# A change to a kernel

A Trainium2 kernel in raw Bass. Each change is traced through the code before it is run; then its result is given, and at the end why.

## The inputs

From the reference program:

~~~python
D_MODEL = 1024
BATCH = 1
SEQ = 256
DEPTH = 2
H_A = 8
DH_A = 128
D_CQ = 256
ROT_A = DH_A // 4
H_IDX = 8
D_IDX = 64
ROT_IDX = D_IDX // 4
TOPK_MAX = 256
Q_BLOCK = 128
ROPE_THETA = 500000.0
MAX_POS_OFFSET = 1024
N_R = 64
H_R = D_MODEL // N_R
D_R = H_R * N_R
LORA_W = 64
LORA_A = 64
LORA_V = 32
LORA_G = 128
GN_EPS = 64e-5
D_FF = ((8 * D_MODEL // 3 + 127) // 128) * 128
CONV_W = 3
LN_EPS = 1e-5
ATT_SIZES = (D_CQ, DH_A, DH_A, D_IDX, H_IDX)
RWKV_SIZES = (D_R, D_R, D_R, LORA_W, LORA_A, LORA_G)
N_ATT = sum(ATT_SIZES)
N_GATE = 2 * D_MODEL
N_RWKV = sum(RWKV_SIZES)
N_IN0 = N_ATT + N_GATE + N_RWKV
N_IN = N_IN0 + LORA_V
kernel_name = 'hybrid_dsa_rwkv7_deepnorm_trunk'
~~~

The reference program's inputs, by name, type and shape:

~~~text
x: float32 [1, 256, 1024]
positions: int32 [1, 256]
w_in0: float32 [1024, 5960]
w_in_rest: float32 [1, 1024, 5992]
b_gate: float32 [2, 2048]
g_cq: float32 [2, 256]
w_uq: float32 [2, 256, 1024]
w_iq: float32 [2, 256, 512]
g_ik: float32 [2, 64]
b_ik: float32 [2, 64]
w_oa: float32 [2, 1024, 1024]
mu_rwkv: float32 [2, 3328]
mu_vres: float32 [1, 32]
w0: float32 [2, 1024]
w2: float32 [2, 64, 1024]
a0: float32 [2, 1024]
a2: float32 [2, 64, 1024]
v0: float32 [1, 1024]
v2: float32 [1, 32, 1024]
g2: float32 [2, 128, 1024]
k_k: float32 [2, 1024]
k_a: float32 [2, 1024]
r_k: float32 [2, 16, 64]
g_lnx: float32 [2, 1024]
b_lnx: float32 [2, 1024]
w_ob: float32 [2, 1024, 1024]
w_out: float32 [2, 1024, 1024]
ln1_g: float32 [2, 1024]
ln1_b: float32 [2, 1024]
w_up: float32 [2, 1024, 5632]
conv_w: float32 [2, 3, 2816]
conv_b: float32 [2, 2816]
w_down: float32 [2, 2816, 1024]
ln2_g: float32 [2, 1024]
ln2_b: float32 [2, 1024]
~~~

## The kernel

This version passes the check below. Parts that the changes do not touch are left out, as marked.

~~~python
import math
from contextlib import ExitStack
import numpy as np
# ... lines 4 to 9 stand in the diff
ACT = mybir.ActivationFunctionType
AX = mybir.AxisListType.X
P = 128
D = 1024
T = 256
DEPTH = 2
TT = T // P
KB = D // P
ALPHA = (2 * DEPTH) ** 0.25
H_A, DH_A, D_CQ, ROT_A = 8, 128, 256, 32
# ... lines 20 to 25 left out
D_FF = ((8 * D // 3 + 127) // 128) * 128
FB = D_FF // P
N_ATT = D_CQ + 2 * DH_A + D_IDX + H_IDX
N_GATE = 2 * D
# ... lines 30 to 34 left out
CH = 64
NCH = T // CH
GROUPS = 4
GB = KB // GROUPS
NU = GB * NCH
NEG = -1e30
TAKEN = -3e38
RING = 4
def stream_order(layer):
# ... lines 44 to 50 left out
    s += [("oa", i) for i in range(KB)] + [("ob", i) for i in range(KB)] + [("out", i) for i in range(KB)]
    for i in range(FB):
        s += [("up", i), ("up", FB + i)]
    s += [("down", i) for i in range(FB)]
    return s
def rkv_slots(g):
# ... lines 57 to 62 stand in the diff
NCPAR = sum(w for _, w in CPAR)
DPAR = [("omu", 27), ("hw0", 8), ("ha0", 8), ("hv0", 8), ("hgate", 16), ("hka", 8), ("omhka", 8)]
DPAR_AT = {n: sum(w for _, w in DPAR[:i]) for i, (n, _) in enumerate(DPAR)}
# ... lines 66 to 71 left out
class Steps:
    def __init__(self, sem, names):
        self.sem, self.names, self.value, self.next = sem, names, {}, 0
# ... lines 75 to 77 left out
    def __call__(self, r, name):
        return self.sem, self.value[r, name]
    def inc(self, r, name):
        self.next += 1
        assert self.value[r, name] == self.next, (r, name, self.value[r, name], self.next)
        return self.sem, 1
def trunk(nc, x_in, pos_in, stream, lora_in, cpar_in, rpar_in, const_in, masks_in, out):
    ctx = ExitStack()
# ... lines 86 to 91 stand in the diff
        def bank(n):
            return ps[:, n, :]
        def units(n):
            return ps[:, n:n + 2, :].rearrange("p k (u s) -> p (k u) s", s=P)
        def unit64(n):
            return ps[:, n, :].rearrange("p (u s) -> p u s", s=CH)
        def tok(n):
# ... lines 99 to 108 stand in the diff
        lora = sb("lora", [P, 3, T])
        cpar = sb("cpar", [P, DEPTH, NCPAR])
        dpar = sb("dpar", [P, NDPAR])
        const = sb("const", [P, NCONST])
        masks = sb("masks", [P, 2, LEVELS, CH], U32)
# ... lines 114 to 126 left out
        pT = scratch[:, 768:1536].rearrange("p (a n) -> p a n", a=2)
        sines = sb("sines", [P, 2, TT, NFR])
        ang = sb("ang", [P, 3, TT, NFR])
# ... lines 130 to 151 stand in the diff
        pend = sb("pend", [P, 2, GB, NCH])
        yt = sb("yt", [P, NU, CH])
        sq = W
        bv = sb("bv", [P, GB, T])
        ssm, rn, rnT = sb("ssm", [P, 8]), sb("rn", [P, 8]), sb("rnT", [8, P])
# ... lines 157 to 165 stand in the diff
        def by_unit(t):
            return t.rearrange("p b (c s) -> p (b c) s", s=CH)
        def vs(r):
            g = r % GROUPS
            return v_first[:, GB * g:GB * g + GB, :] if r < GROUPS else vs_own[:, :, :]
# ... lines 171 to 183 left out
        landed = [sem(f"slot{i}_landed") for i in range(RING)]
        slot_used = sem("slot_used")
        inputs_in = sem("inputs_in")
        lora_landed = sem("lora_landed")
        rows_landed = sem("rows_landed")
        stored = sem("stored")
        zeroed = sem("zeroed")
        tables_dve = sem("tables_dve")
        kid_half = sem("kid_half")
        tables = sem("tables")
        def used(l, kind, i):
            return slot_used, SLOT_AT[l, kind, i] + 1
        def pair_slots(n):
            kind, i = n
            return {"lora": [("lora", 0), ("lora", 1)], "vres": [("vres", 0)],
                    "rkv": [("rkv", 8 * (i % 3) + GB * (i // 3) + b) for b in range(GB)],
                    "gate": [("gate", 2 * i), ("gate", 2 * i + 1)],
                    "oa": [("oa", 2 * i), ("oa", 2 * i + 1)], "ob": [("ob", 2 * i), ("ob", 2 * i + 1)],
                    "up": [("up", i), ("up", FB + i)]}[kind]
        pairs = []
        for l in L2:
            seen = []
            for s in stream_order(l):
                kind, i = s
                n = {"lora": ("lora", 0), "vres": ("vres", 0), "rkv": ("rkv", i % 8 // 2 * 3 + i // 8),
                     "gate": ("gate", i // 2), "oa": ("oa", i // 2), "ob": ("ob", i // 2),
                     "up": ("up", i % FB)}.get(kind)
                if n and n not in seen:
                    seen.append(n)
            pairs += [(l, n) for n in seen]
        pair_at = {n: d for d, n in enumerate(pairs)}
        def pair_done(l, n):
# ... lines 216 to 232 stand in the diff
        dve_x = by_layer("dve_x", [f"mix{i}" for i in range(4)]
                         + sum([[f"{w}add", f"{w}st", f"{w}mv", f"{w}c", f"{w}n"] for w in "AB"], []))
        act_lora = by_layer("act_lora", ["tanh"])
        pool_x = by_layer("pool_x", ["Aeps", "A", "Beps", "B"])
        pe_att = by_layer("pe_att", ["cqT", "kT", "qiT", "qT"] + [f"s{i}" for i in range(6)]
# ... lines 238 to 249 left out
        pe_prep = Steps(sem("pe_prep"), [["zw", "za"] + (["zv"] if r >= GROUPS else []) + ["ss", "rnT", "rnx"]
                                         for r in range(R)])
        act_prep = Steps(sem("act_prep"), [["kk2", "thw", "tha", "P", "Pp", "iP", "kt"]
                                           + (["thv"] if r >= GROUPS else []) for r in range(R)])
        dve_prep = Steps(sem("dve_prep"), [["s", "cum", "cp", "pend", "ss", "rnT"]
# ... lines 255 to 269 left out
        dve_y = by_round("dve_y", ["m", "m2", "yc", "v8", "yr", "yb1", "yb"])
# ... lines 271 to 274 left out
        def _(sp):
            sp.dma_start(x_tok[:, :, :], x_in.rearrange("(a p) d -> p a d", p=P)).then_inc(inputs_in, 16)
            sp.dma_start(const[:, :], const_in).then_inc(inputs_in, 16)
            for n in range(RING):
                sp.dma_start(ring[:, n, :], stream[n]).then_inc(landed[n], 16)
# ... lines 280 to 293 stand in the diff
        @block.gpsimd
        def _(pool):
            def zero_bd(l):
# ... lines 297 to 303 stand in the diff
                for t in again:
                    last = pool.memset(t[:, :, :], 0.0)
                last.then_inc(zeroed, 1)
# ... lines 307 to 314 left out
            def norm_rows(l, w):
# ... lines 316 to 318 left out
                else:
                    pool.wait_ge(*dve_x(l, "An"))
# ... lines 321 to 324 left out
            def norm_rsqrt(l, w):
                pool.wait_ge(*dve_x(l, f"{w}mv"))
# ... lines 327 to 338 left out
            for l in L2:
# ... lines 340 to 348 left out
                pool.tensor_tensor(small[:, 8:12], small[:, 4:8], half[:, 0:4], ALU.pow
                                   ).then_inc(*pool_att.inc(l, "rs"))
                head_norm(GROUPS * l)
                for g in range(GROUPS):
                    r = GROUPS * l + g
                    pool.wait_ge(*dve_prep(r, "arc"))
# ... lines 355 to 358 left out
                    for name, dst, j, h in steps:
                        pool.tensor_copy(dst[q64(h), :, q64(h)], arc[q64(h), :, j, :]).then_inc(*pool_bd.inc(r, name))
# ... lines 361 to 363 left out
                    pool.wait_ge(*dve_y(r, "v8"))
# ... lines 365 to 374 left out
        def _(pe):
            def slot(l, kind, i):
                n = SLOT_AT[l, kind, i]
                pe.wait_ge(landed[n % RING], 16 * (n // RING + 1))
                return ring[:, n % RING, :]
            def pair_pieces(l, n, rhs):
                d = pair_at[l, n]
                dst = tok(d % 2)
                def piece(b, name, k0):
                    if b == 0 and k0 == 0 and d >= 2:
                        pe.wait_ge(*pair_free(*pairs[d - 2]))
                    w = slot(l, *name)
                    for kb in range(k0, k0 + 4):
                        mm = pe.matmul(dst[:, b, :], w[:, kb * P:kb * P + P], rhs[:, kb, :],
                                       start=(kb == 0), stop=(kb == KB - 1))
                    if k0:
                        mm.then_inc(slot_used, 1)
                return [lambda b=b, name=name, k0=k0: piece(b, name, k0)
                        for b, name in enumerate(pair_slots(n)) for k0 in (0, 4)]
# ... lines 394 to 403 stand in the diff
                                              x_tok[:, t, (2 * i + b) * P:(2 * i + b + 1) * P], ident)
                    mm.then_inc(*pe_x.inc(l, f"{w}{i}"))
            def prep_1(r):
                l, g = divmod(r, GROUPS)
                if g == 0:
                    pe.wait_ge(*act_lora(l, "tanh"))
# ... lines 410 to 421 left out
            def prep_2(r):
# ... lines 423 to 430 left out
                pe.wait_ge(*act_prep(r, "tha"))
# ... lines 432 to 437 left out
            def prep_3(r):
                pe.wait_ge(*pool_prep(r, "rn"))
                pe.transpose(bank(7)[0:8, 128:256], rn[:, :], ident).then_inc(*pe_prep.inc(r, "rnT"))
# ... lines 441 to 449 left out
            def y_back(r):
                pe.wait_ge(*dve_y(r, "yr"))
                if (r + 1) % GROUPS:
                    pe.wait_ge(*dve_prep(r + 1, "kkn"))
# ... lines 454 to 592 left out
            for l in L2:
# ... lines 594 to 597 left out
                for c in range(5):
                    w = slot(l, "att", c)
                    n = min(P, N_ATT - c * P)
                    for t in range(TT):
                        dst = bank(2 + t)[:, c * P:c * P + n] if c < 4 else bank(4)[:, t * P:t * P + n]
# ... lines 603 to 635 left out
                mm.then_inc(slot_used, 1)
                for j in range(2):
# ... lines 638 to 644 left out
                    mm.then_inc(slot_used, 1)
# ... lines 646 to 665 left out
                r0 = GROUPS * l
                for p in (prep_1, prep_2, prep_3, prep_4):
                    p(r0)
                for g in range(GROUPS):
# ... lines 670 to 675 left out
                    gate = sum([pair_pieces(l, ("gate", 2 * g + i), xT) for i in range(2)], [])
# ... lines 677 to 683 left out
                    gaps[11].append(lambda: att_values(l, g))
                    def fill(n):
                        for p in gaps[n]:
# ... lines 687 to 714 stand in the diff
                act.wait_ge(*pair_done(l, n))
                src = tok(pair_at[l, n] % 2)
                for b, m in enumerate(blocks):
                    last = act.activation(dst[:, b, :], src[:, b, :], ACT.Identity, scale=dp("omu", m))
                last.then_inc(*act_dense.inc(l, n))
            def rkv(l, g, t):
# ... lines 721 to 724 left out
                dst = [rs[:, :, :], ks[:, :, :], vs(r)][t]
                shift_scaled(l, ("rkv", 3 * g + t), dst, [8 * t + GB * g + b for b in range(GB)])
            def gate(l, i):
                act.wait_ge(*pair_done(l, ("gate", i)))
                src = tok(pair_at[l, ("gate", i)] % 2)
                for b in range(2):
                    last = act.activation(gates[:, 2 * i + b, :], src[:, b, :], ACT.Tanh, scale=0.5,
                                          bias=dp("hgate", 2 * i + b))
                last.then_inc(*act_dense.inc(l, ("gate", i)))
# ... lines 734 to 740 stand in the diff
                if r:
                    act.wait_ge(*pe_wkv(r - 1, "bonus"))
                for b in range(GB):
                    last = act.activation(tmp[:, b, :], ks[:, b, :], ACT.Square, scale=cp(l, "k_k", GB * g + b))
                last.then_inc(*act_prep.inc(r, "kk2"))
            def prep_tanh(r, what, bias, dst, src):
                g = r % GROUPS
                act.wait_ge(*pe_prep(r, {"thw": "zw", "tha": "za", "thv": "zv"}[what]))
# ... lines 749 to 751 left out
            def prep_exp(r):
                g = r % GROUPS
                act.wait_ge(*dve_prep(r, "cp"))
                act.activation(flat(dA), flat(dB), ACT.Exp, scale=-DECAY).then_inc(*act_prep.inc(r, "P"))
                act.activation(flat(dC), flat(dC), ACT.Exp, scale=-DECAY).then_inc(*act_prep.inc(r, "Pp"))
                act.activation(flat(dB), flat(dB), ACT.Exp, scale=DECAY).then_inc(*act_prep.inc(r, "iP"))
                act.wait_ge(*pe_prep(r, "ss"))
                act.wait_ge(*act_prep(r, "tha"))
# ... lines 760 to 777 left out
            def att_pT(l, g):
                act.wait_ge(*pe_att(l, f"pT{g}"))
                act.copy(pT, ps[:, 6:8, 0:384]).then_inc(*act_att.inc(l, f"pT{g}"))
            def att_o(l, g):
                act.wait_ge(*pe_att(l, f"o{g}"))
                act.copy(oT[:, 2 * g:2 * g + 2, :], tok(6)).then_inc(*act_att.inc(l, f"o{g}"))
            def levels(r, lev):
                act.wait_ge(*pe_wkv(r, f"W{lev}"))
# ... lines 786 to 788 left out
                act.copy(W_bd[q64(0), :, q64(0)], unit64(2)[q64(0)]).then_inc(*act_wkv.inc(r, f"W{lev}"))
# ... lines 790 to 796 left out
            for l in L2:
                r0 = GROUPS * l
                xT_out(l, "T")
                act.wait_ge(*used(l, "att", 4))
# ... lines 801 to 845 left out
                for i in range(6):
# ... lines 847 to 849 left out
                    act.activation(rel[:, i % 2, :], bank(2 + i % 2), ACT.Relu).then_inc(*act_att.inc(l, f"s{i}"))
# ... lines 851 to 856 left out
                for g in range(GROUPS):
# ... lines 858 to 864 left out
                    act.copy(X[:, :, :], stack.unsqueeze(1).broadcast_to([P, NU, CH])).then_inc(*act_wkv.inc(r, "reset"))
                    act.wait_ge(*(dve_prep(r, "v") if l else dve_dense(l, ("rkv", 3 * g + 2))))
# ... lines 867 to 870 left out
                    act.copy(Vc[:, :, :], unit64(7)).then_inc(*act_wkv.inc(r, "Vc"))
# ... lines 872 to 882 left out
                    if g:
                        act.wait_ge(*dve_y(r - 1, "yb"))
                    act.copy(gT[:, :, :], tok(7)).then_inc(*act_wkv.inc(r, "g"))
# ... lines 886 to 908 left out
                    if nxt and l:
                        prep_tanh(r + 1, "thv", "hv0", kkn, 6)
                    z_out(r, 2)
                    z_out(r, 3)
                    gate(l, 2 * g + 1)
                    act.wait_ge(*pe_wkv(r, f"y{NCH - 1}"))
# ... lines 915 to 922 stand in the diff
                    n = ("up", i)
# ... lines 924 to 934 stand in the diff
                dve.wait_ge(*act_dense(l, n))
                src = tok(pair_at[l, n] % 2)
                for b, m in enumerate(blocks):
                    last = dve.scalar_tensor_tensor(out=dst[:, b, 1:T], in0=src[:, b, 0:T - 1], scalar=cp(l, "mu", m),
                                                    in1=dst[:, b, 1:T], op0=ALU.mult, op1=ALU.add)
                last.then_inc(*dve_dense.inc(l, n))
            def rkv(l, g, t):
                dst = [rs[:, :, :], ks[:, :, :], vs(GROUPS * l + g)][t]
# ... lines 943 to 957 left out
            def prep_decay(r):
# ... lines 959 to 961 left out
                dve.tensor_scalar(flat(dA), flat(dA), 0.5, 0.5, ALU.mult, ALU.add).then_inc(*dve_prep.inc(r, "s"))
                dve.wait_ge(*dve_prep(r, "s"))
                dve.tensor_tensor_scan(flat(dB), C["scan"], flat(dA), 0.0, ALU.mult, ALU.add).then_inc(*dve_prep.inc(r, "cum"))
                dve.wait_ge(*dve_prep(r, "cum"))
                dve.tensor_tensor(flat(dC), flat(dB), flat(dA), ALU.subtract).then_inc(*dve_prep.inc(r, "cp"))
            def prep_sum(r):
                dve.wait_ge(*act_prep(r, "P"))
                dve.tensor_copy(pend[:, r % 2, :, :], dA[:, :, CH - 1::CH]).then_inc(*dve_prep.inc(r, "pend"))
                dve.wait_ge(*pe_prep(r, "ss"))
                dve.tensor_scalar(ssm[:, :], bank(7)[:, 0:8], 1e-24, None, ALU.max).then_inc(*dve_prep.inc(r, "ss"))
            def prep_rn(r):
                dve.wait_ge(*pe_prep(r, "rnT"))
                dve.tensor_copy(rnT[:, :], bank(7)[0:8, 128:256]).then_inc(*dve_prep.inc(r, "rnT"))
# ... lines 975 to 991 left out
            def prep_rest(r):
# ... lines 993 to 997 left out
                last.then_inc(*dve_prep.inc(r, "kkn"))
                dve.wait_ge(*act_prep(r, "kt"))
                dve.wait_ge(*dve_prep(r, "kkn"))
                dve.tensor_tensor(flat(ks), flat(ks), flat(tmp), ALU.mult).then_inc(*dve_prep.inc(r, "k2"))
                dve.scalar_tensor_tensor(out=flat(tha), in0=flat(tha), scalar=1.0, in1=flat(kkn), op0=ALU.add, op1=ALU.mult
                                         ).then_inc(*dve_prep.inc(r, "kb"))
# ... lines 1004 to 1049 left out
            def level(r, lev):
                dve.wait_ge(*act_wkv(r, f"W{lev}"))
                dve.tensor_copy(W_bd[q64(1), :, q64(1)], unit64(2)[q64(1)]).then_inc(*dve_wkv.inc(r, f"W{lev}"))
                if lev < LEVELS - 1:
                    dve.wait_ge(*pe_wkv(r, f"XW{lev}"))
                    dve.copy_predicated(X[:, :, :], mask_of(1, lev), unit64(3)).then_inc(*dve_wkv.inc(r, f"X{lev}"))
# ... lines 1056 to 1060 left out
                last.then_inc(*dve_wkv.inc(r, f"Y{lev}"))
            def chunk(r, c):
# ... lines 1063 to 1065 left out
                if c < NCH - 1:
                    src = two(4)
                    dve.wait_ge(*pe_wkv(r, f"S{c}"))
                    if c:
# ... lines 1070 to 1072 left out
                        src = Sa[:, :, :]
                    dve.tensor_tensor(S[:, c % 2, :, :], src, pend[:, r % 2, :, c:c + 1].broadcast_to([P, GB, CH]), ALU.mult
                                      ).then_inc(*dve_wkv.inc(r, f"S{c}"))
            def y_center(r):
                dve.wait_ge(*act_y(r, "y"))
                dve.tensor_reduce(g8[:, 0, :], yt[:, :, :], AX, ALU.add).then_inc(*dve_y.inc(r, "m"))
                dve.wait_ge(*dve_y(r, "m"))
                dve.tensor_scalar(g8[:, 1, :], g8[:, 0, :], -1.0 / N_R, None, ALU.mult).then_inc(*dve_y.inc(r, "m2"))
                dve.wait_ge(*dve_y(r, "m2"))
                dve.tensor_tensor(yt[:, :, :], yt[:, :, :], g8[:, 1, :].unsqueeze(2).broadcast_to([P, NU, CH]), ALU.add
                                  ).then_inc(*dve_y.inc(r, "yc"))
            def y_var(r):
                dve.wait_ge(*act_y(r, "sq"))
                dve.tensor_reduce(g8[:, 2, :], sq[:, :, :], AX, ALU.add).then_inc(*dve_y.inc(r, "v8"))
            def y_scale(r):
# ... lines 1088 to 1091 left out
                last.then_inc(*dve_y.inc(r, "yr"))
            def y_out(r):
                g = r % GROUPS
                dve.wait_ge(*act_y(r, "yn"))
                dve.tensor_tensor(flat(yt), flat(yt), flat(bv), ALU.add).then_inc(*dve_y.inc(r, "yb1"))
                dve.wait_ge(*dve_y(r, "yb1"))
                dve.tensor_tensor(flat2(yb[:, GB * g:GB * g + GB, :]), flat(yt), flat(gT), ALU.mult
                                  ).then_inc(*dve_y.inc(r, "yb"))
            def bonus(r):
                dve.wait_ge(*pe_wkv(r, "bonus"))
                dve.tensor_tensor(flat(bv), bank(6), flat2(vs(r)), ALU.mult).then_inc(*dve_wkv.inc(r, "bv"))
# ... lines 1103 to 1117 left out
            def att_norm(l, g):
                dve.wait_ge(*act_att(l, f"e{g}"))
                dve.reciprocal(small[:, 40:44], small[:, 36:40]).then_inc(*dve_att.inc(l, f"rc{g}"))
                dve.wait_ge(*dve_att(l, f"rc{g}"))
                for j in range(4):
# ... lines 1123 to 1128 stand in the diff
                dve.wait_ge(*used(l, kind, n - 1))
                dve.wait_ge(*act_x(l, f"{w}ax"))
                for t in range(TT):
                    for j in range(2):
                        c = slice(512 * j, 512 * j + 512)
                        last = dve.scalar_tensor_tensor(out=x_tok[:, t, c], in0=bank(2 + 2 * t + j), scalar=s,
                                                        in1=x_tok[:, t, c], op0=ALU.mult, op1=ALU.add)
                last.then_inc(*dve_x.inc(l, f"{w}add"))
                dve.wait_ge(*dve_x(l, f"{w}add"))
# ... lines 1138 to 1140 left out
                last.then_inc(*dve_x.inc(l, f"{w}st"))
                dve.wait_ge(*dve_x(l, f"{w}st"))
                for t in range(TT):
                    last = dve.bn_aggr(ln[:, t, 12:14], ln[:, t, 0:12])
                last.then_inc(*dve_x.inc(l, f"{w}mv"))
                dve.wait_ge(*dve_x(l, f"{w}mv"))
# ... lines 1147 to 1150 left out
                last.then_inc(*dve_x.inc(l, f"{w}c"))
                dve.wait_ge(*dve_x(l, f"{w}c"))
# ... lines 1153 to 1156 left out
                last.then_inc(*dve_x.inc(l, f"{w}n"))
# ... lines 1158 to 1172 left out
            dve.tensor_scalar(a1, a1, magic, None, ALU.subtract).then_inc(tables_dve, 1)
# ... lines 1174 to 1182 left out
            for l in L2:
                r0 = GROUPS * l
                if l:
                    dve.wait_ge(*act_dense(l - 1, ("gate", 7)))
# ... lines 1187 to 1246 left out
                for i in range(6):
# ... lines 1248 to 1250 left out
                    for j, h in enumerate(heads):
                        wi = p_tok[:, t, C_IW + h:C_IW + h + 1]
                        src = rel[:, i % 2, j * n:j * n + n]
# ... lines 1254 to 1284 left out
                for g in range(GROUPS):
# ... lines 1286 to 1315 left out
                    if nxt:
                        prep_rest(r + 1)
                    y_center(r)
# ... lines 1319 to 1333 stand in the diff
                                             op1=ALU.mult).then_inc(*dve_dense.inc(l, ("ob", i)))
# ... lines 1335 to 1341 stand in the diff
                    src = tok(pair_at[l, n] % 2)
                    for k in (1, 2):
                        dve.wait_ge(*(act_dense(l, n) if k == 1 else dve_dense(l, (n, "conv1"))))
# ... lines 1345 to 1356 stand in the diff
    w = np.pad(w, ((0, 0), (0, n - w.shape[1])))
    return w.reshape(KB, P, n // P, P).transpose(2, 1, 0, 3).reshape(n // P, P, D)
def _rows(w):
# ... lines 1360 to 1388 left out
def kernel(**inputs):
# ... lines 1390 to 1392 left out
    stream = []
# ... lines 1394 to 1396 left out
    for l in range(DEPTH):
        w_in = a["w_in0"] if l == 0 else a["w_in_rest"][l - 1]
        rw = w_in[:, N_ATT + N_GATE:N_IN0]
        parts = {"att": _blocks(w_in[:, :N_ATT]), "gate": _blocks(w_in[:, N_ATT:N_ATT + N_GATE]),
# ... lines 1401 to 1425 left out
        args.append(nc.dram_tensor(name, v.shape, mybir.dt.from_np(v.dtype), kind="ExternalInput").ap())
# ... lines 1427 to 1430 left out
~~~

## The check

Each version is built for the chip and then run in the instruction-level simulator with its race detector on. The run must end, and the outputs must be finite and agree with the reference within bounds. A version can fail by a data race, a semaphore race, a deadlock, NaN or inf, wrong values, a read of memory that it has not written, or a refusal by the build. The simulator fills memory that was never written with NaN and refuses most reads of bytes that still belong to an earlier tile.

## Change 1, to the kernel above

~~~diff
--- before.py
+++ after.py
@@ -4,6 +4,7 @@
 import concourse.bass as bass
 from concourse import mybir
 F32 = mybir.dt.float32
+F32R = mybir.dt.float32r
 I32 = mybir.dt.int32
 U32 = mybir.dt.uint32
 ALU = mybir.AluOpType
@@ -57,6 +58,10 @@
     return [("rkv", 8 * t + GB * g + b) for t in range(3) for b in range(GB)]
 SLOTS = [(l, *s) for l in range(DEPTH) for s in stream_order(l)]
 SLOT_AT = {s: n for n, s in enumerate(SLOTS)}
+SPLIT = ("oa", "ob", "out", "up", "down")
+SPLITS = [s for s in SLOTS if s[1] in SPLIT]
+SPLIT_AT = {s: m for m, s in enumerate(SPLITS)}
+NS = 4
 CPAR = [("b_gate", 16), ("mu", 27), ("w0", 8), ("a0", 8), ("v0", 8), ("k_k", 8), ("k_a", 8), ("r_k", 8),
         ("g_lnx", 8), ("b_lnx", 8), ("g_cq", 2), ("conv_w", 3 * FB), ("conv_b", FB)]
 CPAR_AT = {n: sum(w for _, w in CPAR[:i]) for i, (n, _) in enumerate(CPAR)}
@@ -86,6 +91,12 @@
     with ctx:
         def sb(name, shape, dt=F32):
             return ctx.enter_context(nc.sbuf_tensor(name, shape, dt))
+        rounded = {}
+        def sb_or_parts(name, shape):
+            with nc.sbuf_tensor(f"{name}_r", shape, F32R) as t:
+                pass
+            rounded[name] = t
+            return sb(name, shape)
         def sem(name):
             return ctx.enter_context(nc.semaphore(name))
         ps = ctx.enter_context(nc.psum_tensor("ps", [P, 8, 512], F32))
@@ -99,10 +110,10 @@
             return ps[:, n, :].rearrange("p (b t) -> p b t", t=T)
         ring = sb("ring", [P, RING, D])
         x_tok = sb("x_tok", [P, TT, D])
-        xT = sb("xT", [P, KB, T])
-        gates = sb("gates", [P, 2 * KB, T])
-        yb = sb("yb", [P, KB, T])
-        oT = sb("oT", [P, H_A, T])
+        xT = sb_or_parts("xT", [P, KB, T])
+        gates = sb_or_parts("gates", [P, 2 * KB, T])
+        yb = sb_or_parts("yb", [P, KB, T])
+        oT = sb_or_parts("oT", [P, H_A, T])
         qT = oT
         v_first = sb("v_first", [P, KB, T])
         lora_w = sb("lora_w", [P, 3, D])
@@ -130,22 +141,25 @@
         pos = sb("pos", [P, TT], I32)
         posf = sb("posf", [P, TT])
         ln = sb("ln", [P, TT, 24])
-        rs, ks, vs_own = sb("rs", [P, GB, T]), sb("ks", [P, GB, T]), sb("vs", [P, GB, T])
-        dA, dB, dC = sb("dA", [P, GB, T]), sb("dB", [P, GB, T]), sb("dC", [P, GB, T])
-        tha, tmp, kkn = sb("tha", [P, GB, T]), sb("tmp", [P, GB, T]), sb("kkn", [P, GB, T])
+        rs_ks, vs_dC = sb_or_parts("rs_ks", [P, 2, GB, T]), sb_or_parts("vs_dC", [P, 2, GB, T])
+        tha_kkn, X_Y = sb_or_parts("tha_kkn", [P, 2, GB, T]), sb_or_parts("X_Y", [P, 2, NU, CH])
+        rs, ks = rs_ks[:, 0, :, :], rs_ks[:, 1, :, :]
+        vs_own, dC = vs_dC[:, 0, :, :], vs_dC[:, 1, :, :]
+        tha, kkn = tha_kkn[:, 0, :, :], tha_kkn[:, 1, :, :]
+        dA, dB, tmp = sb("dA", [P, GB, T]), sb("dB", [P, GB, T]), sb("tmp", [P, GB, T])
         gT = sb("gT", [P, GB, T])
-        arc = sb("arc", [P, NU, 2, CH])
+        arc = sb_or_parts("arc", [P, NU, 2, CH])
         qiT = arc[:, :, :, :].rearrange("p (h a) b s -> p h (a b s)", h=4)
         vtmp = scratch[:, 1024:1536]
-        a_bd, r_bd = sb("a_bd", [P, NU, P]), sb("r_bd", [P, NU, P])
-        b_bd, k_bd, v_bd = sb("b_bd", [P, NU, P]), sb("k_bd", [P, NU, P]), sb("v_bd", [P, NU, P])
+        a_bd, r_bd = sb_or_parts("a_bd", [P, NU, P]), sb_or_parts("r_bd", [P, NU, P])
+        b_bd, k_bd, v_bd = sb_or_parts("b_bd", [P, NU, P]), sb_or_parts("k_bd", [P, NU, P]), sb("v_bd", [P, NU, P])
         W_bd = k_bd
         kt_bd = v_bd
-        nT_bd, ak_bd = sb("nT_bd", [P, NU, P]), sb("ak_bd", [P, NU, P])
-        rb_bd, rk_bd = sb("rb_bd", [P, NU, P]), sb("rk_bd", [P, NU, P])
+        nT_bd, ak_bd = sb_or_parts("nT_bd", [P, NU, P]), sb_or_parts("ak_bd", [P, NU, P])
+        rb_bd, rk_bd = sb_or_parts("rb_bd", [P, NU, P]), sb_or_parts("rk_bd", [P, NU, P])
         bt_bd = sb("bt_bd", [P, NU, P])
-        Y_bd, y_bd = sb("Y_bd", [P, NU, P]), sb("y_bd", [P, NU, P])
-        X, Y, W = sb("X", [P, NU, CH]), sb("Y", [P, NU, CH]), sb("W", [P, NU, CH])
+        Y_bd, y_bd = sb_or_parts("Y_bd", [P, NU, P]), sb("y_bd", [P, NU, P])
+        X, Y, W = X_Y[:, 0, :, :], X_Y[:, 1, :, :], sb("W", [P, NU, CH])
         Vc = sb("Vc", [P, NU, CH])
         Zs, Qs, S = sb("Zs", [P, GB, CH]), sb("Qs", [P, GB, CH]), sb("S", [P, 2, GB, CH])
         Sa = sb("Sa", [P, GB, CH])
@@ -157,9 +171,26 @@
         g8 = sb("g8", [P, 5, NU])
         q_tok = [gates[:, 4 * j:4 * j + 4, :].rearrange("p (a b) s -> p a (b s)", a=TT) for j in range(2)]
         lnrow = [bt_bd[:, :, :].rearrange("p u s -> p (u s)"), v_bd[:, :, :].rearrange("p u s -> p (u s)")]
-        hid_parts = [a_bd, r_bd, b_bd, k_bd, nT_bd, ak_bd]
-        def hid(i):
-            return hid_parts[i // 4][:, 2 * (i % 4):2 * (i % 4) + 2, :].rearrange("p a b -> p (a b)")
+        def words(name):
+            t = rounded[name]
+            if len(t.shape) == 3:
+                return t[:, :, :].rearrange("p a b -> p (a b)")
+            return t[:, :, :, :].rearrange("p a b c -> p (a b c)")
+        def f32(parts):
+            return parts.bitcast(F32)
+        w_hi = [words(t) for t in ("rb_bd", "rk_bd", "Y_bd", "arc")]
+        w_lo = [words(t) for t in ("rs_ks", "vs_dC", "tha_kkn", "X_Y")]
+        o_hi = [words(t) for t in ("a_bd", "r_bd")]
+        yb_hi = [words(t) for t in ("b_bd", "k_bd")]
+        mix_hi = [rounded["gates"][:, KB + i, :] for i in range(KB)]
+        mix_lo = [rounded["gates"][:, i, :] for i in range(KB)]
+        xT_hi, xT_lo = rounded["xT"], rounded["oT"]
+        hid_hi = [words(t)[:, T * i:T * i + T] for t in ("a_bd", "r_bd", "b_bd", "k_bd", "nT_bd", "ak_bd") for i in range(4)]
+        hid_lo = ([rounded["gates"][:, i, :] for i in range(2 * KB)] + [rounded["yb"][:, i, :] for i in range(KB)])
+        def block_of(t, i):
+            return t[i // 4][:, T * (i % 4):T * (i % 4) + T]
+        def four(t, k):
+            return t[:, 4 * k:4 * k + 4, :].rearrange("p a b -> p (a b)")
         conv = [dA, dB]
         def flat(t):
             return t[:, :, :].rearrange("p a b -> p (a b)")
@@ -216,17 +247,23 @@
             return used(l, *pair_slots(n)[-1])
         shifted = ("lora", "vres", "rkv")
         act_dense = Steps(sem("act_dense"), [sum([[n] if n[0] in shifted + ("gate",) else
-                                                  [n, (n, "tanh")] if n[0] == "up" else []
+                                                  [n, (n, "tanh"), (n, "hi")] if n[0] == "up" else []
                                                   for k, n in pairs if k == l], []) for l in L2])
         dve_dense = Steps(sem("dve_dense"), [sum([[n] if n[0] in shifted + ("oa", "ob") else
-                                                  [(n, "conv1"), (n, "conv"), (n, "silu"), n] if n[0] == "up" else []
+                                                  [(n, "conv1"), (n, "conv"), (n, "silu"), (n, "whole"), n] if n[0] == "up" else []
                                                   for k, n in pairs if k == l], []) for l in L2])
         def pair_free(l, n):
-            return act_dense(l, n) if n[0] == "gate" else dve_dense(l, n)
+            return act_dense(l, n) if n[0] == "gate" else dve_dense(l, (n, "whole") if n[0] == "up" else n)
         def by_layer(name, steps):
             return Steps(sem(name), [steps] * DEPTH)
         def by_round(name, steps):
             return Steps(sem(name), [steps] * R)
+        per_layer = len(SPLITS) // DEPTH
+        act_split = by_layer("act_split", list(range(per_layer)))
+        dve_split = by_layer("dve_split", list(range(per_layer)))
+        parts = ["o", "yb"] + [f"mix{i}" for i in range(4)]
+        act_parts = by_layer("act_parts", parts)
+        dve_parts = by_layer("dve_parts", parts + [f"x{i}" for i in range(4)])
         pe_x = by_layer("pe_x", [f"T{i}" for i in range(4)] + [f"U{i}" for i in range(4)])
         act_x = by_layer("act_x", [f"T{i}" for i in range(4)] + ["Aax"] + [f"U{i}" for i in range(4)] + ["Bax"])
         dve_par = by_layer("dve_par", ["dpar", "lsig"])
@@ -280,14 +317,27 @@
             sp.dma_start(pos[:, :], pos_in).then_inc(inputs_in, 16)
             sp.dma_start(flat(cpar), cpar_in).then_inc(inputs_in, 16)
             sp.dma_start(masks[:, :, :, :].rearrange("p a l c -> p (a l c)"), masks_in).then_inc(inputs_in, 16)
-            with sp.Fori(1, len(SLOTS) // RING) as i:
-                for n in range(RING):
-                    sp.wait_ge(slot_used, i * RING + (n + 1 - RING))
-                    sp.dma_start(ring[:, n, :], stream[bass.ds(i * RING + n, 1)].rearrange("a p d -> p (a d)")
-                                 ).then_inc(landed[n], 16)
-            for n in range(len(SLOTS) // RING * RING, len(SLOTS)):
-                sp.wait_ge(slot_used, n + 1 - RING)
-                sp.dma_start(ring[:, n % RING, :], stream[n]).then_inc(landed[n % RING], 16)
+            def refill(n, k, wait, value):
+                sp.wait_ge(wait, value)
+                src = stream[n] if isinstance(n, int) else stream[bass.ds(n, 1)].rearrange("a p d -> p (a d)")
+                sp.dma_start(ring[:, k, :], src).then_inc(landed[k], 16)
+            n = RING
+            while n < len(SLOTS):
+                split = SLOTS[n - RING] in SPLIT_AT
+                end = n
+                while end < len(SLOTS) and (SLOTS[end - RING] in SPLIT_AT) == split:
+                    end += 1
+                wait = dve_split.sem if split else slot_used
+                less = n - SPLIT_AT[SLOTS[n - RING]] - 1 if split else RING - 1
+                first, last = -(-n // RING), end // RING
+                for m in range(n, first * RING):
+                    refill(m, m % RING, wait, m - less)
+                with sp.Fori(first, last) as i:
+                    for k in range(RING):
+                        refill(i * RING + k, k, wait, i * RING + (k - less))
+                for m in range(last * RING, end):
+                    refill(m, m % RING, wait, m - less)
+                n = end
             sp.wait_ge(*dve_x(DEPTH - 1, "Bn"))
             sp.dma_start(out.rearrange("(a p) d -> p a d", p=P), x_tok[:, :, :]).then_inc(stored, 16)
             sp.wait_ge(stored, 16)
@@ -297,7 +347,7 @@
                 again = [a_bd, r_bd, b_bd, k_bd, v_bd, nT_bd, ak_bd, y_bd]
                 if l:
                     pool.wait_ge(*dve_x(l - 1, "Bn"))
-                    again = [a_bd, r_bd, b_bd, k_bd, v_bd, nT_bd, ak_bd]
+                    again = [a_bd, r_bd, b_bd, k_bd, v_bd, nT_bd, ak_bd, rb_bd, rk_bd, Y_bd]
                 else:
                     pool.memset(kiT[:, :, :], 0.0)
                     again += [rb_bd, rk_bd, Y_bd]
@@ -394,10 +444,30 @@
             def pair(l, n, rhs):
                 for p in pair_pieces(l, n, rhs):
                     p()
+            def slot_parts(l, kind, i):
+                m = SPLIT_AT[l, kind, i]
+                pe.wait_ge(*dve_split(l, m % per_layer))
+                return w_hi[m % NS], w_lo[m % NS]
+            def product(dst, left, right, start, stop):
+                (lh, ll), (rh, rl) = left, right
+                pe.matmul(dst, lh, rh, start=start, stop=False)
+                pe.matmul(dst, lh, rl, start=False, stop=False)
+                return pe.matmul(dst, ll, rh, start=False, stop=stop)
+            def split_pair(l, n, rhs, wait=None):
+                d = pair_at[l, n]
+                pe.wait_ge(*pair_free(*pairs[d - 2]))
+                for b, name in enumerate(pair_slots(n)):
+                    w = slot_parts(l, *name)
+                    for kb in range(KB):
+                        if wait and b == 0:
+                            wait(kb)
+                        mm = product(tok(d % 2)[:, b, :], [x[:, kb * P:kb * P + P] for x in w], rhs(kb),
+                                     kb == 0, kb == KB - 1)
+                    mm.then_inc(slot_used, 1)
             def transposed_x(l, w):
                 for i in range(4):
                     if i >= 2:
-                        pe.wait_ge(*act_x(l, f"{w}{i - 2}"))
+                        pe.wait_ge(*(act_x(l, f"T{i - 2}") if w == "T" else dve_parts(l, f"x{i - 2}")))
                     for b in range(2):
                         for t in range(TT):
                             mm = pe.transpose(tok(i % 2)[:, b, t * P:t * P + P],
@@ -687,28 +757,33 @@
                             if p:
                                 p()
                     wkv(r0 + g, fill)
+                pe.wait_ge(*dve_parts(l, "o"))
+                split_pair(l, ("oa", 0), lambda kb: (block_of(o_hi, kb), rounded["oT"][:, kb, :]))
+                split_pair(l, ("oa", 1), lambda kb: (block_of(o_hi, kb), rounded["oT"][:, kb, :]))
                 y_back(r0 + GROUPS - 1)
+                for i in (2, 3):
+                    split_pair(l, ("oa", i), lambda kb: (block_of(o_hi, kb), rounded["oT"][:, kb, :]))
+                pe.wait_ge(*dve_parts(l, "yb"))
                 for i in range(4):
-                    pair(l, ("oa", i), oT)
-                pe.wait_ge(*dve_y(r0 + GROUPS - 1, "yb"))
-                for i in range(4):
-                    pair(l, ("ob", i), yb)
+                    split_pair(l, ("ob", i), lambda kb: (block_of(yb_hi, kb), rounded["yb"][:, kb, :]))
                 def token_major(kind, n, lhs, wait):
                     for i in range(n):
-                        w = slot(l, kind, i)
+                        w = slot_parts(l, kind, i)
                         wait(i)
                         for t in range(TT):
                             for j in range(2):
-                                mm = pe.matmul(bank(2 + 2 * t + j), lhs(i)[:, t * P:t * P + P], w[:, j * 512:j * 512 + 512],
-                                               start=(i == 0), stop=(i == n - 1))
+                                mm = product(bank(2 + 2 * t + j), [x[:, t * P:t * P + P] for x in lhs(i)],
+                                             [x[:, j * 512:j * 512 + 512] for x in w], i == 0, i == n - 1)
                         mm.then_inc(slot_used, 1)
-                token_major("out", KB, lambda i: gates[:, i, :], lambda i: pe.wait_ge(*dve_x(l, f"mix{i // 2}")))
+                token_major("out", KB, lambda i: (mix_hi[i], mix_lo[i]),
+                            lambda i: pe.wait_ge(*dve_parts(l, f"mix{i // 2}")))
                 pe.wait_ge(*dve_x(l, "An"))
                 transposed_x(l, "U")
-                pe.wait_ge(*act_x(l, "U3"))
                 for i in range(FB):
-                    pair(l, ("up", i), xT)
-                token_major("down", FB, hid, lambda i: pe.wait_ge(*dve_dense(l, ("up", i))))
+                    split_pair(l, ("up", i), lambda kb: (xT_hi[:, kb, :], xT_lo[:, kb, :]),
+                               (lambda kb: pe.wait_ge(*dve_parts(l, f"x{kb // 2}"))) if i == 0 else None)
+                token_major("down", FB, lambda i: (hid_hi[i], hid_lo[i]),
+                            lambda i: pe.wait_ge(*dve_dense(l, ("up", i))))
         @block.scalar
         def _(act):
             def shift_scaled(l, n, dst, blocks):
@@ -734,7 +809,18 @@
             def xT_out(l, w):
                 for i in range(4):
                     act.wait_ge(*pe_x(l, f"{w}{i}"))
-                    act.copy(xT[:, 2 * i:2 * i + 2, :], tok(i % 2)).then_inc(*act_x.inc(l, f"{w}{i}"))
+                    dst = xT if w == "T" else xT_hi
+                    act.copy(dst[:, 2 * i:2 * i + 2, :], tok(i % 2)).then_inc(*act_x.inc(l, f"{w}{i}"))
+            def split_hi(l, m):
+                k = l * per_layer + m
+                n = SLOT_AT[SPLITS[k]]
+                act.wait_ge(landed[n % RING], 16 * (n // RING + 1))
+                if m >= NS:
+                    act.wait_ge(*used(*SPLITS[k - NS]))
+                act.copy(w_hi[k % NS], ring[:, n % RING, :]).then_inc(*act_split.inc(l, m))
+            def splits_up_to(l, end):
+                for m in range(act_split.next - l * per_layer, min(end, per_layer)):
+                    split_hi(l, m)
             def prep_kk(r):
                 l, g = divmod(r, GROUPS)
                 act.wait_ge(*dve_dense(l, ("rkv", 3 * g + 1)))
@@ -915,8 +1001,24 @@
                     act.copy(yt[:, :, :], unit64(5)).then_inc(*act_y.inc(r, "y"))
                     act.wait_ge(*dve_y(r, "yc"))
                     act.activation(sq[:, :, :], yt[:, :, :], ACT.Square).then_inc(*act_y.inc(r, "sq"))
+                for k in range(2):
+                    last = act.copy(o_hi[k], four(oT, k))
+                last.then_inc(*act_parts.inc(l, "o"))
+                splits_up_to(l, NS)
                 y_norm(r0 + GROUPS - 1)
+                act.wait_ge(*dve_y(r0 + GROUPS - 1, "yb"))
+                for k in range(2):
+                    last = act.copy(yb_hi[k], four(yb, k))
+                last.then_inc(*act_parts.inc(l, "yb"))
+                for i in range(4):
+                    splits_up_to(l, 2 * i + 2 + NS)
+                for i in range(4):
+                    splits_up_to(l, KB + 2 * i + 2 + NS)
+                    act.wait_ge(*dve_x(l, f"mix{i}"))
+                    act.copy(rounded["gates"][:, KB + 2 * i:KB + 2 * i + 2, :], gates[:, 2 * i:2 * i + 2, :]
+                             ).then_inc(*act_parts.inc(l, f"mix{i}"))
                 act.mul(flat(x_tok), flat(x_tok), ALPHA).then_inc(*act_x.inc(l, "Aax"))
+                splits_up_to(l, 3 * KB + NS)
                 xT_out(l, "U")
                 act.mul(flat(x_tok), flat(x_tok), ALPHA).then_inc(*act_x.inc(l, "Bax"))
                 for i in range(FB):
@@ -924,11 +1026,16 @@
                     act.wait_ge(*pair_done(l, n))
                     if i >= 2:
                         act.wait_ge(*dve_dense(l, ("up", i - 2)))
-                    c = conv[i % 2][:, 0, :]
+                    c, th = conv[i % 2][:, 0, :], conv[i % 2][:, 1, :]
                     act.activation(c, tok(pair_at[l, n] % 2)[:, 0, :], ACT.Identity, scale=cp(l, "conv_w", 2 * FB + i),
                                    bias=cp(l, "conv_b", i)).then_inc(*act_dense.inc(l, n))
+                    splits_up_to(l, 3 * KB + 2 * i + 1 + NS)
                     act.wait_ge(*dve_dense(l, (n, "conv")))
-                    act.activation(conv[i % 2][:, 1, :], c, ACT.Tanh, scale=0.5).then_inc(*act_dense.inc(l, (n, "tanh")))
+                    act.activation(th, c, ACT.Tanh, scale=0.5).then_inc(*act_dense.inc(l, (n, "tanh")))
+                    splits_up_to(l, 3 * KB + 2 * i + 2 + NS)
+                    act.wait_ge(*dve_dense(l, (n, "whole")))
+                    act.copy(hid_hi[i], th).then_inc(*act_dense.inc(l, (n, "hi")))
+                splits_up_to(l, per_layer)
         @block.vector
         def _(dve):
             def shift_add(l, n, dst, blocks):
@@ -1123,6 +1230,19 @@
                     a, n = (j * T, T) if j < 2 else (2 * T + (j - 2) * P, P)
                     last = dve.tensor_scalar(lg[:, a:a + n], lg[:, a:a + n], small[:, 40 + j:41 + j], None, ALU.mult)
                 last.then_inc(*dve_att.inc(l, f"pn{g}"))
+            def splits_up_to(l, end):
+                for m in range(dve_split.next - l * per_layer, min(end, per_layer)):
+                    k = l * per_layer + m
+                    n = SLOT_AT[SPLITS[k]]
+                    dve.wait_ge(*act_split(l, m))
+                    dve.tensor_tensor(w_lo[k % NS], ring[:, n % RING, :], f32(w_hi[k % NS]), ALU.subtract
+                                      ).then_inc(*dve_split.inc(l, m))
+            def mix_rest(l, i):
+                dve.wait_ge(*act_parts(l, f"mix{i}"))
+                parts = rounded["gates"]
+                dve.tensor_tensor(parts[:, 2 * i:2 * i + 2, :], gates[:, 2 * i:2 * i + 2, :],
+                                  f32(parts[:, KB + 2 * i:KB + 2 * i + 2, :]), ALU.subtract
+                                  ).then_inc(*dve_parts.inc(l, f"mix{i}"))
             def layer_norm(l, w, kind, n):
                 s = 0.5 if w == "A" else 1.0
                 i = 2 * l + "AB".index(w)
@@ -1319,15 +1439,27 @@
                     if nxt:
                         prep_bonus(r + 1)
                     y_var(r)
+                dve.wait_ge(*act_parts(l, "o"))
+                for k in range(2):
+                    last = dve.tensor_tensor(four(rounded["oT"], k), four(oT, k), f32(o_hi[k]), ALU.subtract)
+                last.then_inc(*dve_parts.inc(l, "o"))
+                splits_up_to(l, 2)
                 y_scale(r0 + GROUPS - 1)
+                splits_up_to(l, NS)
                 y_out(r0 + GROUPS - 1)
+                dve.wait_ge(*act_parts(l, "yb"))
+                for k in range(2):
+                    last = dve.tensor_tensor(four(rounded["yb"], k), four(yb, k), f32(yb_hi[k]), ALU.subtract)
+                last.then_inc(*dve_parts.inc(l, "yb"))
                 for i in range(4):
+                    splits_up_to(l, 2 * i + 2 + NS)
                     dve.wait_ge(*pair_done(l, ("oa", i)))
                     dve.wait_ge(*act_dense(l, ("gate", 7)))
                     dst = flat2(gates[:, 2 * i:2 * i + 2, :])
                     dve.scalar_tensor_tensor(out=dst, in0=dst, scalar=1.0, in1=bank(pair_at[l, ("oa", i)] % 2), op0=ALU.add,
                                              op1=ALU.mult).then_inc(*dve_dense.inc(l, ("oa", i)))
                 for i in range(4):
+                    splits_up_to(l, KB + 2 * i + 2 + NS)
                     dve.wait_ge(*pair_done(l, ("ob", i)))
                     dst = flat2(gates[:, KB + 2 * i:KB + 2 * i + 2, :])
                     dve.scalar_tensor_tensor(out=dst, in0=dst, scalar=1.0, in1=bank(pair_at[l, ("ob", i)] % 2), op0=ALU.add,
@@ -1335,7 +1467,15 @@
                     dve.wait_ge(*dve_dense(l, ("ob", i)))
                     a = flat2(gates[:, 2 * i:2 * i + 2, :])
                     dve.tensor_tensor(a, a, dst, ALU.add).then_inc(*dve_x.inc(l, f"mix{i}"))
+                    if i:
+                        mix_rest(l, i - 1)
+                mix_rest(l, 3)
+                splits_up_to(l, 3 * KB + NS)
                 layer_norm(l, "A", "out", KB)
+                for i in range(4):
+                    dve.wait_ge(*act_x(l, f"U{i}"))
+                    dve.tensor_tensor(xT_lo[:, 2 * i:2 * i + 2, :], tok(i % 2), f32(xT_hi[:, 2 * i:2 * i + 2, :]), ALU.subtract
+                                      ).then_inc(*dve_parts.inc(l, f"x{i}"))
                 for i in range(FB):
                     n = ("up", i)
                     c, th = conv[i % 2][:, 0, :], conv[i % 2][:, 1, :]
@@ -1345,12 +1485,17 @@
                         dve.scalar_tensor_tensor(out=c[:, k:T], in0=src[:, 0, 0:T - k], scalar=cp(l, "conv_w", (2 - k) * FB + i),
                                                  in1=c[:, k:T], op0=ALU.mult, op1=ALU.add
                                                  ).then_inc(*dve_dense.inc(l, (n, "conv1" if k == 1 else "conv")))
+                    splits_up_to(l, 3 * KB + 2 * i + 1 + NS)
                     dve.wait_ge(*act_dense(l, (n, "tanh")))
                     dve.scalar_tensor_tensor(out=c, in0=th, scalar=1.0, in1=c, op0=ALU.add, op1=ALU.mult
                                              ).then_inc(*dve_dense.inc(l, (n, "silu")))
                     dve.wait_ge(*dve_dense(l, (n, "silu")))
-                    dve.scalar_tensor_tensor(out=hid(i), in0=c, scalar=0.5, in1=src[:, 1, :], op0=ALU.mult, op1=ALU.mult
-                                             ).then_inc(*dve_dense.inc(l, n))
+                    dve.scalar_tensor_tensor(out=th, in0=c, scalar=0.5, in1=src[:, 1, :], op0=ALU.mult, op1=ALU.mult
+                                             ).then_inc(*dve_dense.inc(l, (n, "whole")))
+                    splits_up_to(l, 3 * KB + 2 * i + 2 + NS)
+                    dve.wait_ge(*act_dense(l, (n, "hi")))
+                    dve.tensor_tensor(hid_lo[i], th, f32(hid_hi[i]), ALU.subtract).then_inc(*dve_dense.inc(l, n))
+                splits_up_to(l, per_layer)
                 layer_norm(l, "B", "down", FB)
 def _blocks(w):
     n = -(-w.shape[1] // P) * P
~~~

### Trace

1. The hunks, in order.
- `F32R`, `SPLIT`, `SPLIT_AT`, `NS = 4`: names and counts for the split weights.
- `sb_or_parts`: an F32R tensor is opened and closed, then the F32 tensor is allocated. It is used for xT, gates, yb, oT, rs_ks, vs_dC, tha_kkn, X_Y, arc and the `_bd` tiles.
- `w_hi`, `w_lo`, `o_hi`, `yb_hi`, `mix_*`, `xT_hi`, `xT_lo`, `hid_*`: F32R views of dead buffers.
- Semaphores: `act_split`, `dve_split`, `act_parts`, `dve_parts`, and new steps "hi" and "whole". `pair_free` changes for "up".
- SP: refills wait on `dve_split` or `slot_used`.
- Pool: the layer 1 zeroing adds rb_bd, rk_bd, Y_bd.
- PE: `product`, `split_pair` (banks 0 and 1), `token_major` (banks 2 to 5), a new wait in `transposed_x`, and the removal of `pe.wait_ge(*act_x(l, "U3"))`.
- ACT and DVE: split loops, mix parts, x parts, hid parts.

2. Aliasing. Does the F32 tile share the bytes of the F32R tile? The F32R tile is released before the F32 allocation of equal size, so a stack-like allocator returns the same place. The pages do not spell out the allocator. The text is built on that and the views have equal byte sizes: rb_bd is 8×128 = 1024 words per partition, one ring slot; rs_ks is 2×2×256 = 1024 words; X_Y is 2×8×64 = 1024; arc is 8×2×64 = 1024. `hid_hi` takes 6×4 = 24 blocks for FB = 22, and `hid_lo` takes 16+8 = 24. The sizes agree.

3. SP refill counts. For slot m behind a split slot with split index s, `less = n - SPLIT_AT[...] - 1`, so the wait value is s + 1, which is the DVE count once split s is finished. DVE waits for `act_split` before it reads the slot, so both readers are done. For the other slots the value is m - 3, as before. Closed by `refill(i * RING + k, k, wait, i * RING + (k - less))`.

4. Start of splitting. Are rb_bd, rk_bd, Y_bd and arc dead? ACT reaches `splits_up_to(l, NS)` after `act.wait_ge(*pe_wkv(r, f"y{NCH - 1}"))` of the last round, so PE has finished the unit matmuls. The same wait covers a_bd and r_bd for `o_hi`. DVE's `w_lo` follows `act_split`. The readers of ks, kkn and X lie earlier in that round, partly in left-out lines.

5. Deadlock around `y_back`. PE runs oa 0 and oa 1 first, needing splits 0 to 3. ACT makes them before `y_norm`; DVE makes 0 and 1 before `y_scale` and 2 and 3 after it, but before `y_out`. `y_scale` needs the variance, not `y_back`. PE then reaches `y_back`, ACT's `y_norm` proceeds, then `y_out`. No cycle. Splits 4 and 5 need `used` of oa slots 0 and 1, which PE has consumed by then. oa 2 needs `pair_free` of oa 0, which DVE does after splits 4 and 5.

6. ob, mix and out. ACT goes up to 8 + 2i + 6 splits before waiting on mix i: for i = 0 up to 14, whose last two need ob slots 8 and 9 used; for i = 3 up to 20, needing 18 and 19 free of slots 14 and 15, that is ob 3. DVE does the same count before its `pair_done`. `mix_rest` lags one behind, and PE's out matmuls wait on `dve_parts` mix. The in-place writes to gates are ordered by `act_parts`. This part holds.

7. Up-split availability. "up" split 24 is the first of the up phase (3·KB = 24). Both engines run `splits_up_to(l, 3 * KB + NS)`, so splits 24 to 27 are issued before DVE's `layer_norm` and before ACT's `xT_out(l, "U")`. Therefore `slot_parts` for up 0 is satisfied well before U3 exists. It gives no late ordering.

8. Transposes "U". PE writes U0 to `tok(0)`, U1 to `tok(1)`, then waits x0 and writes U2 to bank 0, then waits x1 and writes U3 to bank 1. ACT copies each bank into `xT_hi`, and DVE then subtracts from the same bank into `xT_lo`, incrementing x{i}. Up to i = 3 the reuse of a bank is guarded by `dve_parts(l, f"x{i - 2}")`.

9. What guards banks 0 and 1 after U3? The removed line waited for ACT's U3 copy, which covered U2 and U3. The new wait is inside `split_pair`: `if wait and b == 0: wait(kb)`, where `wait(0)` is `dve_parts x0`. At kb = 0 PE needs only x0, which it already passed before U2.

10. The bank of up 0. Layer 0 has lora (d 0), twelve rkv and eight gate pairs (1 to 20), oa (21 to 24), ob (25 to 28), so up 0 has d = 29, bank 1, provided layer 0 has no vres slot. `pe.wait_ge(*pair_free(*pairs[d - 2]))` is ob 2, long met because An follows it. Parity does not save it: bank 1 holds U3 and bank 0 holds U2, and x0 says nothing about either.

11. The order by hand. PE issues the four U3 transposes into bank 1 (`tok(1)`, both b), then up 0: `pair_free` met, split 24 met, x0 met. It issues `product(tok(1)[:, 0, :], ..., start=True)` at once. ACT's copy of U3 begins only after `pe_x U3`, and DVE's read for x3 later still. PE has no wait on either until kb = 6 (`x{6 // 2}` = x3). The matmuls for kb = 0 to 5 may write columns 0 to 255 of bank 1 while, or before, ACT and DVE read them. By the PSUM page of the Trainium skill, two engines on one bank and quadrant at once collide, and nothing stalls them.

12. Could another wait hide it? kb = 2 waits x1, already met; kb = 4 waits x2, whose data is in bank 0 and whose DVE read precedes x3. None orders kb = 0 after x3. The write also destroys U3, so the values would be bad too, but the unordered accesses are met first.

13. The rest. Later ups reuse bank parity through "whole", set after DVE's last read of `src[:, 1, :]`; ACT's read precedes it. The layer 1 zeroing waits on Bn, after PE's down matmuls. These hold.

14. Weighing. One fault stands: up 0's first matmuls overwrite the bank of U3 with only x0 awaited, on every schedule. The forecast is an unordered PSUM access between PE and ACT/DVE in layer 0.

Verdict before the run: it fails with a data race (chance of passing: 4 in 100).

### Result

The version failed with a data race.

~~~text
PsumBankConflict: PSUM bank conflict (core 0): Activation READ(ps) and the earlier PE WRITE(ps) both use PSUM bank 1, partitions 0-31, and nothing orders them: the earlier instruction is PE instruction #2014 and engine Activation is only synchronized with PE instructions through #2012.
Prior Instruction I-2881 :  PE Matmult out=[dt.float32@ps_set+512:[[4096, 128], [1, 256]]] in=[dt.float32r@oT_r_set:[[2048, 128], [1, 256]], dt.float32r@rb_bd_r_set:[[1024, 128], [1, 128]]] start_tensor_calc=False stop_tensor_calc=False tile_size=(128, 128) tile_position=(0, 0) 
Current Instruction I-8733 : ACT TensorCopy wait:S[pe_x]>=8 out=[dt.float32r@xT_r_set+1536:[[2048, 128], [1, 512]]] in=[dt.float32@ps_set+512:[[4096, 128], [1, 512]]]  update:S[act_x]++1
~~~

## Trying a fix

Steps 9 to 11 found it: PE #2014 multiplies `rb_bd_r` by `oT_r` (`xT_lo`, kb 0) into bank 1 while Activation's U3 copy (`pe_x` >= 8) covers PE only through #2012. PE must await `x3`, which follows both readers of U3, before up 0.

~~~diff
--- before.py
+++ after.py
@@ -780,4 +780,5 @@
                 pe.wait_ge(*dve_x(l, "An"))
                 transposed_x(l, "U")
+                pe.wait_ge(*dve_parts(l, "x3"))
                 for i in range(FB):
                     split_pair(l, ("up", i), lambda kb: (xT_hi[:, kb, :], xT_lo[:, kb, :]),
~~~

DVE raises `x3` after its read of U3 and after waiting for ACT's U3 copy, so both banks are free before any up product, in both layers. No cycle arises: the chain to `x3` needs only the transposes and splits whose slots are already released. The waits at each kb become redundant but harmless. What remains is a hidden fault in the buffers reused in layer 1, partly ordered by left-out lines, or in the rounding. Chance of passing: 85 in 100.

The patched version passed the check.

The run bears out the missing order on bank 1: with `x3` awaited after `transposed_x(l, "U")`, the patched version passes; it was not run on a chip. The patch cures the fault. It gives up the start of up 0 on the early x parts, an overlap that its bank did not permit while U3 lay there. Awaiting `x3` in the callback at kb = 0 would serve as well.

## Why change 1 failed

The deciding rule comes from the message and the Trainium skill's PSUM page: two engines must not use one bank and quadrant at once. The removed `pe.wait_ge(*act_x(l, "U3"))` kept the first up matmul behind the copy of U3 before the change, when DVE did not yet read the bank. A chip would be harmed when the accesses overlap (collision error, wrong data), or when the write lands before the reads (lost U3 values).

The trace in hindsight. The forecast was right, and step 11 decided it. Step 1 overstates the use of `sb_or_parts`, since v_bd, bt_bd and y_bd stay plain `sb` tiles. It also calls all the views ones of dead buffers, while `mix_lo` lies over values of gates that `mix_rest` still reads as it writes, as step 6 notes. Step 10 assumed that layer 0 has no vres pair, because the stream order is partly left out; the printed bank 1 settles that. Step 2's aliasing of the two allocations was inferred, and step 4 rested partly on left-out lines; the patched version keeps both unchanged and passes. Step 12's bad values depend on the write landing before the reads; no run shows them.

To carry over. When one wait is split into finer waits on the operand pieces, check separately that every earlier reader of the output's PSUM bank, in the quadrants that the matmul writes, is done before the first matmul, since the old wait may have guarded that too.
